# A change to a kernel

A Trainium2 kernel in raw Bass. Each change is traced through the code before it is run; then its result is given, and at the end why.

## The inputs

From the reference program:

~~~python
D_MODEL = 2048
BATCH = 1
SEQ = 256
DEPTH = 1
HEAD_DIM = 128
N_HEADS = D_MODEL // HEAD_DIM
MIX_W = N_HEADS * HEAD_DIM
A_HEADS = 3 * N_HEADS // 8
C_HEADS = N_HEADS // 4
B_HEADS = N_HEADS - A_HEADS - C_HEADS
A_W = A_HEADS * HEAD_DIM
B_W = B_HEADS * HEAD_DIM
C_W = C_HEADS * HEAD_DIM
DIL_PATTERNS = ((128, 1), (512, 4), (2048, 16))
BAND_BLK = 128
NSA_KV = 2
NSA_GROUP = B_HEADS // NSA_KV
KV_W = NSA_KV * HEAD_DIM
CMP_LEN = 32
CMP_STRIDE = 16
SLC_LEN = 64
SLC_TOPN = 8
NSA_WINDOW = 512
FORCE = 1e4
MOBA_BLK = 256
MOBA_TOPK = 3
GATHER_QBLK = 16
REL_BUCKETS = 32
REL_MAX_DIST = 1024
PEER_HEADS = 8
PEER_NKEYS = 128
PEER_EXPERTS = PEER_NKEYS * PEER_NKEYS
PEER_DQ = 256
PEER_TOPK = 16
PEER_TOKBLK = 128
PLE_DIM = 256
EPS = 1e-6
PROJ_SPLITS = (A_W, A_W, A_W, B_W, KV_W, KV_W, KV_W, KV_W, KV_W, KV_W, 3 * B_HEADS, C_W, C_W, C_W)
PROJ_COLS = sum(PROJ_SPLITS)
PROJ_BOUNDS = tuple(int(c) for c in np.cumsum(PROJ_SPLITS)[:-1])
_drawn_inputs = setup_inputs
def setup_inputs(seed: int = 0) -> dict:
    key = jax.random.key(seed)
    k = jax.random.split(key, 20)
    f32 = jnp.float32
    def nrm(kk, shape, scale):
        return jax.random.normal(kk, shape, f32) * scale
    return {
        'x': nrm(k[0], (BATCH, SEQ, D_MODEL), 1.0),
        'p': nrm(k[1], (DEPTH, BATCH, SEQ, PLE_DIM), 1.0),
        'ln_mix': 1.0 + nrm(k[2], (DEPTH, D_MODEL), 0.02),
        'w_in': nrm(k[3], (DEPTH, D_MODEL, PROJ_COLS), D_MODEL ** -0.5),
        'cmp_wk': nrm(k[4], (DEPTH, CMP_LEN, HEAD_DIM, HEAD_DIM), (CMP_LEN * HEAD_DIM) ** -0.5),
        'cmp_wv': nrm(k[5], (DEPTH, CMP_LEN, HEAD_DIM, HEAD_DIM), (CMP_LEN * HEAD_DIM) ** -0.5),
        'cmp_pos': nrm(k[6], (DEPTH, CMP_LEN, HEAD_DIM), 0.1),
        'out_norm': 1.0 + nrm(k[7], (DEPTH, MIX_W), 0.02),
        'w_out': nrm(k[8], (DEPTH, MIX_W, D_MODEL), MIX_W ** -0.5),
        'rel_bias': nrm(k[9], (REL_BUCKETS, N_HEADS), 0.5),
        'ln_ffn': 1.0 + nrm(k[10], (DEPTH, D_MODEL), 0.02),
        'peer_wq': nrm(k[11], (DEPTH, D_MODEL, PEER_HEADS * PEER_DQ), D_MODEL ** -0.5),
        'peer_keys': nrm(k[12], (DEPTH, PEER_HEADS, 2, PEER_NKEYS, PEER_DQ // 2), (PEER_DQ // 2) ** -0.5),
        'peer_u': nrm(k[13], (DEPTH, PEER_EXPERTS, D_MODEL), D_MODEL ** -0.5),
        'peer_v': nrm(k[14], (DEPTH, PEER_EXPERTS, D_MODEL), PEER_HEADS ** -0.5),
        'ln_ple': 1.0 + nrm(k[15], (DEPTH, D_MODEL), 0.02),
        'ple_gate': nrm(k[16], (DEPTH, D_MODEL, D_MODEL), D_MODEL ** -0.5),
        'ple_proj': nrm(k[17], (DEPTH, PLE_DIM, D_MODEL), PLE_DIM ** -0.5),
        'ln_final': 1.0 + nrm(k[18], (D_MODEL,), 0.02),
    }
def setup_inputs(seed=0):
    import zlib
    import numpy as np
    out = dict(_drawn_inputs(seed))
    spreads = {}
    factors = {'out_norm': 2.83, 'ln_ffn': 8.617, 'ln_ple': 64.0, 'ln_final': 8.126}
    for name, (base, spread) in spreads.items():
        noise = np.random.default_rng([zlib.crc32(name.encode()), seed]).standard_normal(out[name].shape)
        drawn = base * np.exp(spread * noise) if base else spread * noise
        out[name] = __import__('jax').numpy.asarray(drawn.astype(out[name].dtype))
    for name, factor in factors.items():
        out[name] = (out[name] * factor).astype(out[name].dtype)
    return out
~~~

## The kernel

This version passes the check below. Parts that the changes do not touch are left out, as marked.

~~~python
import math
import numpy as np
import concourse.bass as bass
from concourse import mybir
SEQ, D, HD = 256, 2048, 128
P = 128
TT = SEQ // P
KT = D // P
A_H, B_H, C_H, KV = 6, 6, 4, 2
NH = A_H + B_H + C_H
GROUP = B_H // KV
GATES = 3 * B_H
# ... lines 13 to 15 left out
PEER_H, NKEYS, TOPK = 8, 128, 16
# ... lines 17 to 31 left out
IN_ORDER = [KC // 2, VC // 2, *range(QB // 2, KC // 2), KS // 2, VS // 2, KW // 2, VW // 2,
            *[(u + 2 * n) // 2 for n in range(A_H // 2) for u in (QA, KA, VA)],
            QC // 2, KCC // 2, QC // 2 + 1, KCC // 2 + 1, VCC // 2, VCC // 2 + 1]
AT_GROUP = {g: n for n, g in enumerate(IN_ORDER)}
PLAIN_GROUPS = 3
def accumulators():
    of_chunk, last_of_group, count = [], [], 0
    for n, g in enumerate(IN_ORDER):
        apart = int(n >= PLAIN_GROUPS and g not in V_GROUPS)
        of_chunk += [count, count + apart]
        count += 1 + apart
        last_of_group.append(count)
    return of_chunk, last_of_group
ACC_OF, EVACS = accumulators()
def by_unit(j):
    return j // 2 >= PLAIN_GROUPS and IN_ORDER[j // 2] not in V_GROUPS
UNIT_ORD = {j: n for n, j in enumerate(j for j in range(2 * len(IN_ORDER)) if by_unit(j))}
Q_UNIT = [*range(QA, QA + A_H), *range(QB, QB + B_H), *range(QC, QC + C_H)]
SQ_UNIT = [*range(KA, KA + A_H), *range(KS, KS + B_H), *range(KCC, KCC + C_H)]
CHUNK_K, CHUNK_C = 8, 256
XP, XK = 4, 4
HALVED = 3
WQ_K, WQ_RING = 8, 4
WQ_PER = KT // WQ_K
WQ_AHEAD = 4
RING = 4
GRING = 8
SIDE, SIDE_FROM = 8, 4
SLOTS = PEER_H * TOPK
# ... lines 61 to 67 stand in the diff
TOKB = 4
RLEN = 384
def bias_table():
    dist = 255 - np.arange(RLEN)
    d = np.maximum(dist, 0)
    exact = BUCKETS // 2
    logd = np.log(np.maximum(d, 1).astype(np.float32) / np.float32(exact))
    large = exact + (logd / np.float32(math.log(MAX_DIST / exact)) * np.float32(BUCKETS - exact)).astype(np.int32)
    bucket = np.where(d < exact, d, np.clip(large, exact, BUCKETS - 1))
    out = np.zeros((BUCKETS + 2, NH + RLEN), np.float32)
    out[BUCKETS, :A_H] = 1.0
    out[BUCKETS + 1, A_H:NH] = 1.0
    out[bucket, NH + np.arange(RLEN)] = 1.0
    count = (dist <= 128).astype(int) + (dist % 4 == 0) + (dist % 16 == 0)
    dilated = np.where((dist >= 0) & (count > 0), np.log(np.maximum(count, 1)), NEG)
    out[BUCKETS, NH:] = dilated
    out[BUCKETS + 1, NH:] = np.where(dist >= 0, 0.0, NEG)
    return out
def calls():
    out = []
    for h in range(B_H):
        g = h // GROUP
        out.append((QB + h, KS + g, VS + g, A_H + h, A_H + h, "full", 3 * h + 1, True, False))
        out.append((QB + h, KW + g, VW + g, A_H + h, A_H + h, "full", 3 * h + 2, False, False))
        out.append((QB + h, g, g, A_H + h, A_H + h, "cmp", 3 * h, False, True))
    for h in range(A_H):
        out.append((QA + h, KA + h, VA + h, h, h, "full", None, True, True))
# ... lines 95 to 109 left out
        self.before, self.per_turn = self.n, per_turn
# ... lines 111 to 114 left out
def build(nc, x, p, ln_mix, w_in, cmp_wk, cmp_wv, cmp_pos, out_norm, w_out, rel_bias, ln_ffn,
# ... lines 116 to 120 left out
    def at(name, offset, shape, dt=fp32):
        return nc.alloc_sbuf_tensor_at(name, shape, dt, offset=base + offset)
# ... lines 123 to 129 left out
    KB = 1024
# ... lines 131 to 152 left out
    wq_ahead = [at(f"wq_ahead{r}", (72, 88, 80, 96)[r] * KB, [P, WQ_K, CHUNK_C]) for r in range(WQ_AHEAD)]
    xf = at("xf", 136 * KB, [P, KT, SEQ])
    fsq = [at(f"fsq{b}", (168 + 2 * b) * KB, [P, TT, CHUNK_C]) for b in range(4)]
    qt = at("qt", 64 * KB, [P, 4, 2, SEQ])
    keyst = at("keyst", 190 * KB, [P, 2 * PEER_H, NKEYS])
    scores = at("scores", 168 * KB, [P, TT * PEER_H, 2, NKEYS])
    keys = at("keys", 176 * KB, [P, 2 * PEER_H, HD])
    pproj = [at(f"pproj{k}", (160, 32)[k] * KB, [P, D]) for k in range(PLE // P)]
    pp_made = at("pp_made", 56 * KB, [P, TT, D])
    ptile = at("ptile", 40 * KB, [P, TT, PLE])
    ptt = at("ptt", 42 * KB, [P, PLE // P, SEQ])
    spread = at("spread", 32 * KB, [P, TT, NKEYS, P])
    rows = [at(f"rows{r}", (96 + 8 * r) * KB, [P, D]) for r in range(GRING)]
    side_row = at("side_row", 160 * KB, [P, D])
    early_rows = [at(f"early_rows{r}", (72, 88, 80)[r] * KB, [P, D]) for r in range(3)] + rows[0:5]
    step0_rows, late_rows = 2 * rows[1:5], rows[5:8] + rows[0:5]
    HOTS = [2, 4]
    o_spread = [190 * KB, 160 * KB]
    tsl = [at("tsl0", 198 * KB, [P, 3, P]), at("tsl1", 201 * KB, [P, 3, P])]
    hots = [[at(f"hots_{t}_{b}", o_spread[t] + 4 * b * KB, [P, 2, TOKB, NKEYS]) for b in range(HOTS[t])] for t in range(TT)]
    hot1 = [[pair[:, 0, :, :] for pair in hots[t]] for t in range(TT)]
    hot2 = [[pair[:, 1, :, :] for pair in hots[t]] for t in range(TT)]
    vraw = [at(f"vraw{r}", 176 * KB + 4 * VDENSE * r, [P, VDENSE]) for r in range(VRING)]
    vlo = [at(f"vlo{r}", 176 * KB + 4 * VDENSE * r, [P, VDENSE], f32r) for r in range(VRING)]
    vhi = [at(f"vhi{b}", 160 * KB + 4 * VDENSE * b, [P, VDENSE], f32r) for b in range(2)]
    vrow = [at(f"vrow{r}", 16 * KB + 4 * VGATH * r, [P, VGATH]) for r in range(5)]
    vrow += [at(f"vrow{r}", 160 * KB + 8 * VDENSE + 4 * VGATH * (r - 5), [P, VGATH]) for r in (5, 6)]
# ... lines 180 to 185 stand in the diff
    sig = [at(f"sig{b}", (152 + 2 * b) * KB, [P, TT * CHUNK_C]) for b in range(2)]
    place, cursor = placer(172 * KB)
    wg = place("wg", [P, KT, GATES])
    wghi = place("wghi", [P, KT, GATES], f32r)
    wglo = place("wglo", [P, KT, GATES], f32r)
    tabl = place("tabl", [BUCKETS + 2, NH + RLEN])
    rvec = at("rvec", 152 * KB, [NH, RLEN])
    assert cursor[0] <= 184 * KB
    place, cursor = placer(188 * KB)
    vct = place("vct", [P, KV, NCMP])
    xcmp = place("xcmp", [P, 2, CMP_LEN, KV, NCMP])
    kct = place("kct", [P, KV, NCMP])
    gates = place("gates", [P, TT, GATES])
    ksb = place("ksb", [KV * NCMP, 2, HD])
    vcm = place("vcm", [P, KV, HD])
    assert cursor[0] <= 200 * KB, cursor[0]
    place, cursor = placer(184 * KB)
    s1 = place("s1", [P, 2, NKEYS])
    s2 = place("s2", [P, 2, NKEYS])
    cand = place("cand", [P, TOPK, TOPK])
    cand2 = place("cand2", [P, TOPK, TOPK])
    pick = place("pick", [P, 2, TOPK, TOPK])
    assert cursor[0] <= 190 * KB
    place, cursor = placer(200 * KB)
    ident = place("ident", [P, P])
    ones = place("ones", [P, P])
    posn = at("posn", 200 * KB + 1024, [CMP_LEN, HD])
# ... lines 213 to 244 left out
    vidx = [place(f"vidx{r}", [P, TT, VBODY // 2], i32) for r in range(2)]
# ... lines 246 to 251 left out
    v_blocks = [slice(sum(VCOLS[:b]), sum(VCOLS[:b + 1])) for b in range(VBLK)]
# ... lines 253 to 284 left out
    TURNS_BEFORE = {s: sum(TURNS[t] for t in stages[:n]) for n, s in enumerate(stages)}
# ... lines 286 to 311 left out
    v_landed = [sem(f"v_landed{r}") for r in range(VRING)]
    chi_ready, clo_ready, vhi_ready, vlo_ready = sem("chi_ready"), sem("clo_ready"), sem("vhi_ready"), sem("vlo_ready")
    v_hi_mm, v_lo_mm = sem("v_hi_products"), sem("v_lo_products")
# ... lines 315 to 326 left out
    CALLS = calls()
# ... lines 328 to 339 left out
    for c, call in enumerate(CALLS):
        if call[7]:
            HEAD_ORD[call[4]] = len(HEAD_ORD)
    LAST = {c: call[4] for c, call in enumerate(CALLS) if call[8]}
# ... lines 344 to 354 left out
    def dots_through(s):
        return (SIDE_FROM * TOPK + (TOPK - 1) * (s - SIDE_FROM)) if not isinstance(s, int) or s >= SIDE_FROM else s * TOPK
# ... lines 357 to 363 left out
    V_TURNS = NKEYS // VBODY
    WIDE_TURNS = 3
    WIDE_BANKS = {"out": [(0, 1), (4, 5)], "gate": [(0, 1), (3, 4)]}
# ... lines 367 to 381 left out
    with block:
        @block.sync
        def _(sp):
# ... lines 385 to 392 left out
            def stream(stage, ngroups, after=None, between=None):
# ... lines 394 to 396 left out
                def turn(i, peeled, narrow=False):
                    for r in range(RING):
# ... lines 399 to 405 left out
                        if narrow:
                            sp.dma_start(raw[r][:, :, :], view[:, r % 2, :, bass.ds(col, CHUNK_C)])\
                                .then_inc(landed[r], 16)
                        else:
                            sp.dma_start(wide(raw[r]), wide_view[:, r, :, bass.ds(2 * i * CHUNK_C, 2 * CHUNK_C)])\
# ... lines 411 to 414 left out
                if stage == "gate":
                    sp.wait_ge(clo_ready, NKEYS)
# ... lines 417 to 476 left out
            def v_load(c, r):
                sp.dma_start(vraw[r % VRING][:, :], vview[:, bass.ds(c, 1), :]
                             .rearrange("q o d -> q (o d)")).then_inc(v_landed[r % VRING], 16)
            for c in range(VBODY):
                if c >= VRING:
                    sp.wait_ge(v_lo_mm, c - VRING + 1)
                v_load(c, c)
            with sp.Fori(1, V_TURNS) as i:
                for r in range(VBODY):
                    sp.wait_ge(v_lo_mm, VBODY * i + r - VRING + 1)
                    v_load(VBODY * i + r, r)
            sp.wait_ge(clo_ready, NKEYS - VRING)
# ... lines 489 to 497 left out
        def _(pool):
# ... lines 499 to 513 left out
            for n, g in enumerate((ln_ffn, ln_ple)):
                pool.dma_start(gainn[n * KT:(n + 1) * KT, :], g[0].rearrange("(k q) -> k q", q=P)).then_inc(small_in, 16)
            def split_first_lo(stage):
                pool.wait_ge(hi_ready[stage], 1)
                pool.tensor_tensor(wlo[0][:, :, :], raw[0][:, :, :], whi[0][:, :, :].bitcast(fp32), ALU.subtract)\
# ... lines 519 to 525 left out
            for kv, unit in ((0, KC), (1, VC)):
                for g in range(KV):
                    a = pr[:, unit + g, :]
                    win = bass.AP(tensor=a.tensor, offset=a.offset, ap=[a.ap[0], [1, CMP_LEN], [CMP_STRIDE, NCMP]])
# ... lines 530 to 535 left out
            tile1 = bass.AP(tensor=rdram.tensor, offset=P - 1, ap=[shift, heads, [1, SEQ]])
            tile0 = bass.AP(tensor=rdram.tensor, offset=SEQ - 1, ap=[shift, heads, [1, P]])
# ... lines 538 to 556 left out
            def unpack(s):
# ... lines 558 to 562 left out
                ps.did(pool.tensor_tensor(pick[:, :, :, :], bidxf[:, :, :, None].broadcast_to([P, 2, TOPK, TOPK]),
                                          iota[:, None, None, 0:TOPK].broadcast_to([P, 2, TOPK, TOPK]), ALU.subtract))
# ... lines 565 to 571 left out
            def name_experts(s, b):
                slots = bass.ds(s * TOPK, TOPK)
# ... lines 574 to 590 left out
            def side_fetch(s, b, row):
                pool.wait_ge(side_dotted, s - SIDE_FROM + 1)
                pool.nop(nofuse=True)
                pool.indirect_dma_start(row[:, :], None, peer_u[0],
                                        bass.IndirectOffsetOnAxis(ap=expert[b][:, SIDE:SIDE + 1], axis=0))\
# ... lines 596 to 602 left out
            def fetch(pairs, peeled, last=False, rings=2 * [late_rows], sides=2 * [None], before=None):
                for b in range(2):
# ... lines 605 to 609 left out
                    for k in range(TOPK):
                        slot = k % GRING
                        if before is not None and k in PIECES_AT:
                            side_product(s - 1, before[0], before[1], PIECES_AT.index(k))
                        if side is None or k != SIDE:
# ... lines 615 to 617 left out
                            elif side is not None:
# ... lines 619 to 624 left out
                            dst = ring[slot]
                            pool.indirect_dma_start(dst[:, :], None, peer_u[0],
                                                    bass.IndirectOffsetOnAxis(ap=expert[b][:, k:k + 1], axis=0))\
                                .then_inc(fetched[slot], 16)
                        if side is not None and k == SIDE_AT:
# ... lines 630 to 656 left out
            def v_index(i, half):
                pool.tensor_copy(vidx[half][:, :, :], by_tile[:, :, bass.ds(VBODY * i + half * VBODY // 2, VBODY // 2)])\
                    .then_inc(vidx_ready, 1)
            def v_fetch(i, half, first=False, last=False):
                idx, count = vidx[half], VBODY // 2
                c0 = VBODY * i + half * count
                pool.wait_ge(vidx_ready, 2 * i + half + 1)
                pool.nop(nofuse=True)
                for j in range(TT * count):
                    if first and j in FIRST_OVER_HOTS:
                        pool.wait_ge(hot2_ready, SPREADS)
                        pool.wait_ge(spread_sb[1], SPREADS)
                    if not first and j % TT == 0:
                        pool.wait_ge(v_used, TT * c0 + j + TT - VROWS)
                        pool.nop(nofuse=True)
                    pool.indirect_dma_start(vrow[j][:, :], None, v_gathered,
                                            bass.IndirectOffsetOnAxis(ap=idx[:, j % TT, j // TT:j // TT + 1], axis=0))\
# ... lines 674 to 677 left out
            def weigh_hots(i, m):
# ... lines 679 to 681 left out
                pool.tensor_tensor(hot2[1][m][:, :, :], hot2[1][m][:, :, :],
                                   tsl[1][:, 2, bass.ds(TOKB * q, TOKB)][:, :, None].broadcast_to([P, TOKB, NKEYS]),
# ... lines 684 to 692 left out
            v_fetch(0, 0, first=True)
            v_fetch(0, 1)
            with pool.Fori(1, V_TURNS - 1) as i:
                v_fetch(i, 0)
                v_fetch(i, 1)
            v_fetch(V_TURNS - 1, 0, last=True)
            v_fetch(V_TURNS - 1, 1, last=True)
            pool.wait_ge(clo_ready, NKEYS)
# ... lines 701 to 708 left out
        def _(act):
# ... lines 710 to 714 left out
            def half_high(c):
# ... lines 716 to 720 left out
                act.copy(whi[n % 2][:, ks, :], raw[n][:, ks, :]).then_inc(hi_ready["in"], 1)
            def split_hi(stage, turn, r, peeled):
# ... lines 723 to 725 left out
                act.copy(whi[r % 2][:, :, :], raw[r][:, :, :]).then_inc(hi_ready[stage], 1)
# ... lines 727 to 752 left out
            act.copy(zsum[0][:, 0:1], ones[:, 0:1]).then_inc(side_dotted, 1)
# ... lines 754 to 765 left out
            def gate_weights_hi():
                act.wait_ge(wg_in, 16)
                act.copy(wghi[:, :, :], wg[:, :, :]).then_inc(gate_split, 1)
# ... lines 769 to 778 left out
            def copy_low_product(j):
# ... lines 780 to 783 left out
                act.copy(pr[:, unit, :], in_bank(j)[:, SEQ:2 * SEQ]).then_inc(low_copied, 1)
# ... lines 785 to 793 left out
            def copy_pt(c):
# ... lines 795 to 798 left out
                act.copy(pts[c % 2][0:rows_, 0:w], bank[4][0:rows_, 0:w]).then_inc(s_pts, 1)
            def head_out(c):
                h = LAST[c]
                act.wait_ge(s_pv, c + 1)
                act.copy(pr[:, Q_UNIT[h], :], bank[6 + HEAD_ORD[h] % 2][:, 0:SEQ]).then_inc(s_ot, 1)
# ... lines 804 to 812 left out
            def y_high(n):
# ... lines 814 to 816 left out
                act.copy(xthi[:, a:b, :], heads(n, Q_UNIT)).then_inc(y_hi, 1)
# ... lines 818 to 868 left out
            def take_keys(n):
                act.wait_ge(kt_mm, n + 1)
                act.copy(keyst[:, 4 * n:4 * n + 4, :], bank[6 + n % 2][:, :].rearrange("p (a k) -> p a k", a=4))\
# ... lines 872 to 886 left out
            def take_queries(g):
# ... lines 888 to 890 left out
                act.copy(qt[:, g % 4, :, :], bank[g % 2][:, :].rearrange("p (u t) -> p u t", u=2)).then_inc(evac["wq"], 1)
# ... lines 892 to 904 left out
            def step_scores(s):
                act.wait_ge(s1_read, 4 * s)
                act.copy(s1[:, :, :], scores[:, bass.ds(s, 1), :, :].rearrange("p o c k -> p (o c) k"))\
                    .then_inc(s1_ready, 1)
            def copy_x(tt):
                act.copy(xps[tt][:, :], xn[:, tt, :]).then_inc(x_copied, 1)
# ... lines 911 to 917 left out
            def gelu(turn, b, side=None):
                s = 2 * turn + b
                if side is not None:
# ... lines 921 to 930 left out
            def first_tile_queries(g):
                act.wait_ge(first_queries, g + 1)
                act.copy(qt[:, g, :, 0:P], bank[g][:, 0:2 * P].rearrange("p (u t) -> p u t", u=2)).then_inc(first_sb, 1)
# ... lines 934 to 937 left out
            def second_tile_queries(g):
                act.wait_ge(mm_done["wq"], WQ_PER * (g + 1))
                act.copy(qt[:, g, :, P:SEQ], bank[3 - g][:, 0:2 * P].rearrange("p (u t) -> p u t", u=2))\
# ... lines 941 to 970 left out
            for k in range(PLE // P):
                act.wait_ge(pt2_mm, k + 1)
                act.copy(ptt[:, k, :], bank[2 + k][:, 0:SEQ]).then_inc(pt2_sb, 1)
            for n in range(8):
                act.wait_ge(pp_mm, n + 1)
                tt, cb = n // 4, n % 4
                act.copy(pp_made[:, tt, cb * 512:(cb + 1) * 512], bank[n % 2][:, :]).then_inc(pp_sb, 1)
# ... lines 978 to 982 left out
            def take_spread(tt, q, m):
                act.wait_ge(spread_mm[tt], q + 1)
                act.copy(spread[:, tt, :, bass.ds(TOKB * q, TOKB)].rearrange("p i t -> p t i"),
                         bank[SPREAD_BANK[m % HOTS[tt]]][:, :].rearrange("p (t i) -> p t i", t=TOKB)).then_inc(spread_sb[tt], 1)
            def tile0_hots(q, m, peeled):
# ... lines 988 to 990 left out
                for c in range(2):
                    for a in range(TOKB):
                        act.activation(h[c][:, a, :], iota[:, :], ACT.Abs, scale=-1.0,
                                       bias=tsl[0][:, c, bass.ds(TOKB * q + a, 1)]).then_inc(hot_dist, 1)
# ... lines 995 to 1000 left out
                for a in range(TOKB):
                    act.activation(h[1][:, a, :], h[1][:, a, :], ACT.Copy,
                                   scale=tsl[0][:, 2, bass.ds(TOKB * q + a, 1)]).then_inc(hot_ready, 1)
            def peer(i, spreading, last, first=False):
                for b in range(2):
# ... lines 1006 to 1009 left out
                    if spreading:
                        q = (2 * (i - HALF) + b) * PER_STEP
                        for m in range(PER_STEP):
                            tile0_hots(q + m, m, first and b == 0)
                            if m >= 1:
                                take_spread(0, q + m - 1, m - 1)
                        take_spread(0, q + PER_STEP - 1, PER_STEP - 1)
                    gelu(i, b, side=rows[7] if isinstance(i, int) and i == 2 else side_row)
            for i in range(2, HALF):
                peer(i, False, False)
            act.wait_ge(tsl_mm[0], 1)
            act.copy(tsl[0][:, :, :], bank[5][:, 0:3 * P].rearrange("p (a t) -> p a t", a=3)).then_inc(tsl_sb[0], 1)
            act.wait_ge(pp_out, 16)
            act.wait_ge(tsl_sb[0], 1)
            peer(HALF, True, False, first=True)
            with act.Fori(HALF + 1, PAIRS - 1) as i:
                peer(i, True, False)
            peer(PAIRS - 1, True, True)
            act.wait_ge(tsl_mm[1], 1)
            act.copy(tsl[1][:, :, :], bank[5][:, 0:3 * P].rearrange("p (a t) -> p a t", a=3)).then_inc(tsl_sb[1], 1)
            with act.Fori(0, SPREADS // 4) as i:
                for m in range(4):
                    take_spread(1, 4 * i + m, m)
            act.wait_ge(spread_sb[1], SPREADS)
            def v_halves(i, r, peeled=False):
                c = VBODY * i + r
                if not (peeled and r < 2):
                    act.wait_ge(v_lo_mm, c - 1)
                act.copy(chi[r % 2][:, :, :], spread[:, :, bass.ds(c, 1), :].rearrange("p a o t -> p a (o t)"))\
                    .then_inc(chi_ready, 1)
                act.wait_ge(v_landed[r % VRING], 16 * (VBODY // VRING * i + r // VRING + 1))
# ... lines 1041 to 1051 stand in the diff
            act.wait_ge(small_sb, 3)
            for n, blk in enumerate(T_BLOCKS):
                for j in range(2):
                    act.wait_ge(tr_done["ple"], 2 * n + j + 1)
                    for u in range(2):
                        k = 4 * blk + 2 * j + u
                        act.activation(xthi[:, k, :], bank[T_BANKS[n % 2][j]][:, u * SEQ:(u + 1) * SEQ], ACT.Copy,
                                       scale=gaint[:, 1, k:k + 1]).then_inc(tr_hi["ple"], 1)
            act.wait_ge(v_used, TT * SLOTS)
            act.wait_ge(sums_added, TT * VBLK)
            for tt in range(TT):
                act.activation(squares[:, tt, :], hres[:, tt, :], ACT.Square, accum_out=ssq[:, tt:tt + 1])\
                    .then_inc(norm_sq["ple"], 1)
            act.wait_ge(norm_root["ple"], 1)
            act.activation(rstd[:, :], ssq[:, :], ACT.Sqrt).then_inc(norm_root["ple"], 1)
            act.wait_ge(norm_done["ple"], 1)
            def group_squares(group):
                cols = bass.ds(group * CHUNK_C, CHUNK_C)
                for tt in range(TT):
                    act.activation(squares[:, tt, cols], hres[:, tt, cols], ACT.Square,
                                   accum_out=ssqs[:, tt, bass.ds(group, 1)]).then_inc(ple_sq, 1)
            def sigmoid_out(group, parity):
                act.wait_ge(mm_done["gate"], products_for(group))
                first = isinstance(group, int) and group == 0
                if not first:
                    act.wait_ge(ple_added, group)
                for tt in range(TT):
                    cols = slice(tt * CHUNK_C, (tt + 1) * CHUNK_C)
                    act.activation(sig[parity][:, cols], group_sum("gate", group)[:, tt, :], ACT.Sigmoid, scale=rstd[:, tt:tt + 1])\
                        .then_inc(evac["gate"], 1)
                if not first:
# ... lines 1083 to 1107 left out
        def _(dve):
# ... lines 1109 to 1113 left out
            def take_lo(c):
                for k in range(c * XK, (c + 1) * XK):
                    dve.wait_ge(tr_hi["mix"], k + 1)
                    dve.scalar_tensor_tensor(out=xtlo[:, k, :], in0=xraw[:, k, :], scalar=gmix[:, k:k + 1],
                                             in1=xthi[:, k, :].bitcast(fp32), op0=ALU.mult, op1=ALU.subtract)\
                        .then_inc(tr_lo["mix"], 1)
            def half_low(c):
# ... lines 1121 to 1123 left out
                dve.tensor_tensor(wlo[n % 2][:, ks, :], raw[n][:, ks, :], whi[n % 2][:, ks, :].bitcast(fp32), ALU.subtract)\
# ... lines 1125 to 1161 left out
            def small_copies():
# ... lines 1163 to 1170 left out
                dve.tensor_tensor(wglo[:, :, :], wg[:, :, :], wghi[:, :, :].bitcast(fp32), ALU.subtract)\
                    .then_inc(gate_split, 1)
            def in_lo(n):
                dve.wait_ge(hi_ready["in"], in_split(n + 1))
                dve.tensor_tensor(wlo[n % 2][:, :, :], raw[n % RING][:, :, :], whi[n % 2][:, :, :].bitcast(fp32),
                                  ALU.subtract).then_inc(lo_ready["in"], 1)
# ... lines 1177 to 1195 left out
            def normalise(c):
# ... lines 1197 to 1201 left out
                if gate is not None:
# ... lines 1203 to 1225 left out
            def y_both(n):
# ... lines 1227 to 1231 left out
                dve.tensor_tensor(xtlo[:, a:b, :], heads(n, Q_UNIT), xthi[:, a:b, :].bitcast(fp32),
                                  ALU.subtract).then_inc(y_lo, 1)
            def y_low(n):
                a, b = GROUPS[n]
                dve.wait_ge(y_hi, (2, 1).index(n) + 1)
                dve.tensor_tensor(xtlo[:, a:b, :], heads(n, Q_UNIT), xthi[:, a:b, :].bitcast(fp32),
                                  ALU.subtract).then_inc(y_lo, 1)
            def out_lo(j):
                dve.wait_ge(hi_ready["out"], j + 1)
                dve.tensor_tensor(wlo[j % 2][:, :, :], raw[j % RING][:, :, :], whi[j % 2][:, :, :].bitcast(fp32),
                                  ALU.subtract).then_inc(lo_ready["out"], 1)
            dve.wait_ge(const_ready, 4)
            for j in range(IN_CHUNKS):
# ... lines 1245 to 1281 left out
                if j == CMP_TR_AT[0]:
                    dve.wait_ge(cmp_tr, 1)
                    for kv, dst in enumerate((kct, vct)):
                        dve.tensor_copy(dst[:, :, :], bank[4][:, kv * P:kv * P + KV * NCMP]
# ... lines 1286 to 1305 left out
            def add_mixer(group, parity):
                dve.wait_ge(mm_done["out"], products_for(group))
                if isinstance(group, int) and group == 0:
                    dve.wait_ge(x_in, 32)
                cols = bass.ds(group * CHUNK_C, CHUNK_C)
# ... lines 1311 to 1363 left out
            def tile1_hots(i, m, peeled):
# ... lines 1365 to 1367 left out
                dve.tensor_tensor(hots[1][m][:, :, :, :], iotap[:, None, None, :].broadcast_to([P, 2, TOKB, NKEYS]),
                                  tsl[1][:, 0:2, bass.ds(TOKB * q, TOKB)][:, :, :, None]
                                  .broadcast_to([P, 2, TOKB, NKEYS]), ALU.is_equal).then_inc(hot2_ready, 1)
            def coefficients(s, b):
# ... lines 1372 to 1375 left out
                dve.scalar_tensor_tensor(out=slot_coef[:, bass.ds(s * TOPK, TOPK)], in0=gel[b][:, :],
                                         scalar=gsum[b][:, :], in1=gexp[b][:, :], op0=ALU.mult, op1=ALU.mult)\
                    .then_inc(coef_ready, 1)
            def peer_step(turn, b, tt, first=False, last=False, ring=late_rows):
                s = 2 * turn + b
                side = not isinstance(s, int) or s >= SIDE_FROM
                for k in range(TOPK):
# ... lines 1383 to 1389 left out
                    if k == 4 and not first:
# ... lines 1391 to 1448 left out
            peer_step(0, 0, 0, first=True, ring=step0_rows)
# ... lines 1450 to 1466 left out
            dve.wait_ge(eaten, dots_through(PEER_STEPS))
            st.did(dve.tensor_copy(iotap[:, :], iota[:, :]))
            st.wait()
            dve.wait_ge(tsl_sb[1], 1)
            for m in range(4):
                tile1_hots(0, m, True)
            with dve.Fori(1, SPREADS // 4) as i:
                for m in range(4):
                    tile1_hots(i, m, False)
            dve.wait_ge(spread_sb[1], SPREADS)
            def use_v_row(i, r, tt, peeled):
                n = TT * r + tt
                dve.wait_ge(fetched[n % VROWS], 16 * (U_FETCHES[n % VROWS] + TT * VBODY // VROWS * i + n // VROWS + 1))
                if not (peeled and r == 0):
                    dve.wait_ge(v_used, TT * VBODY * i + n - TT + 1)
                dve.scalar_tensor_tensor(out=hres[:, tt, 0:VGATH], in0=vrow[n % VROWS][:, :],
                                         scalar=slot_coef[:, bass.ds(VBODY * i + r + tt * SLOTS, 1)],
                                         in1=hres[:, tt, 0:VGATH], op0=ALU.mult, op1=ALU.add).then_inc(v_used, 1)
            def v_lows(i, r, peeled=False):
                c = VBODY * i + r
                dve.wait_ge(chi_ready, c + 1)
                if not (peeled and r < 2):
                    dve.wait_ge(v_hi_mm, c - 1)
                dve.tensor_tensor(clo[r % 2][:, :, :], spread[:, :, bass.ds(c, 1), :].rearrange("p a o t -> p a (o t)"),
                                  chi[r % 2][:, :, :].bitcast(fp32), ALU.subtract).then_inc(clo_ready, 1)
                use_v_row(i, r, 0, peeled)
                dve.wait_ge(vhi_ready, c + 1)
# ... lines 1494 to 1504 stand in the diff
                    cols = hres[:, tt, VGATH + v_blocks[b].start:VGATH + v_blocks[b].stop]
                    dve.tensor_tensor(cols, cols, bank[tt * VBLK + VBLK - 1 - b][:, 0:VCOLS[b]], ALU.add)\
                        .then_inc(sums_added, 1)
            dve.wait_ge(small_sb, 3)
            for n, blk in enumerate(T_BLOCKS):
                for j in range(2):
                    for u in range(2):
                        k = 4 * blk + 2 * j + u
                        dve.wait_ge(tr_hi["ple"], 4 * n + 2 * j + 2)
                        dve.scalar_tensor_tensor(out=xtlo[:, k, :], in0=bank[T_BANKS[n % 2][j]][:, u * SEQ:(u + 1) * SEQ],
                                                 scalar=gaint[:, 1, k:k + 1], in1=xthi[:, k, :].bitcast(fp32),
                                                 op0=ALU.mult, op1=ALU.subtract).then_inc(tr_lo["ple"], 1)
            def ple_root():
                dve.wait_ge(norm_sq["ple"], TT)
                dve.tensor_scalar(ssq[:, :], ssq[:, :], 1.0 / D, EPS, ALU.mult, ALU.add).then_inc(norm_root["ple"], 1)
                dve.wait_ge(norm_root["ple"], 2)
                dve.reciprocal(rstd[:, :], rstd[:, :]).then_inc(norm_done["ple"], 1)
            def add_ple(group, parity):
                dve.wait_ge(evac["gate"], TT * group + TT)
                cols = bass.ds(group * CHUNK_C, CHUNK_C)
                g = sig[parity][:, :].rearrange("p (t c) -> p t c", t=TT)
                st.did(dve.tensor_tensor(g, g, pp[:, :, cols], ALU.mult))
                st.wait()
                dve.tensor_tensor(hres[:, :, cols], hres[:, :, cols], g, ALU.add).then_inc(ple_added, 1)
            def run_gate():
                stage = "gate"
                def split_lo(i, r):
                    dve.wait_ge(hi_ready[stage], RING * i + r + 1)
                    dve.tensor_tensor(wlo[r % 2][:, :, :], raw[r][:, :, :], whi[r % 2][:, :, :].bitcast(fp32),
                                      ALU.subtract).then_inc(lo_ready[stage], 1)
# ... lines 1535 to 1582 left out
        def _(pe):
            def wide_chunk(stage, i, r):
# ... lines 1585 to 1589 left out
                hi, lo = wide(whi[r % 2]), wide(wlo[r % 2])
                for k in range(CHUNK_K // 2):
                    kk = r * CHUNK_K // 2 + k
                    for u in range(TT):
                        cols = slice(u * P, (u + 1) * P)
                        dst = bank[WIDE_BANKS[stage][i % 2][u]][:, :]
                        parts = [(xthi[:, kk, cols], hi[:, k, :]), (xthi[:, kk, cols], lo[:, k, :]),
                                 (xtlo[:, kk, cols], hi[:, k, :])]
                        for n, (a, b) in enumerate(parts):
                            last = pe.matmul(dst, a, b, start=kk == 0 and n == 0, stop=kk == KT - 1 and n == 2)
                last.then_inc(mm_done[stage], 1)
            def chunk(stage, i, r):
# ... lines 1602 to 1605 left out
                for k in range(CHUNK_K):
                    kk = r % 2 * CHUNK_K + k
                    for u in range(2):
# ... lines 1609 to 1611 left out
                        hi, lo = whi[r % 2], wlo[r % 2]
                        dst = acc[:, u * SEQ:(u + 1) * SEQ]
                        parts = [(xthi[:, kk, cols], hi[:, k, :]), (xthi[:, kk, cols], lo[:, k, :]),
                                 (xtlo[:, kk, cols], hi[:, k, :])]
                        for n, (a, b) in enumerate(parts):
                            last = pe.matmul(dst, a, b, start=start and n == 0, stop=stop and n == 2,
# ... lines 1618 to 1635 left out
            def in_chunk(j):
                n, half = j // 2, j % 2
                g, acc, hi, lo = IN_ORDER[n], in_bank(j), whi[j % 2], wlo[j % 2]
# ... lines 1639 to 1644 left out
                if by_unit(j):
                    hi, lo = unit_weights(hi), unit_weights(lo)
                    for k in range(KT):
                        pe.matmul(acc.rearrange("p (a t) -> p a t", a=2), hi[:, k, :], xt2[:, :, k, :], start=k == 0,
                                  stop=False, skip_group_check=True)
                        last = pe.matmul(acc[:, 0:SEQ], lo[:, k, :], xthi[:, k, :], start=False, stop=k == KT - 1,
# ... lines 1651 to 1653 left out
                for k in range(CHUNK_K):
# ... lines 1655 to 1661 left out
                    for u in range(2):
                        cols = slice(u * P, (u + 1) * P)
                        if g in V_GROUPS:
                            parts = [(xthi[:, kk, cols], hi[:, k, :]), (xthi[:, kk, cols], lo[:, k, :]),
                                     (xtlo[:, kk, cols], hi[:, k, :])]
                        else:
                            parts = [(hi[:, k, cols], xthi[:, kk, :]), (hi[:, k, cols], xtlo[:, kk, :]),
                                     (lo[:, k, cols], xthi[:, kk, :])]
                        for m, (a, b) in enumerate(parts):
# ... lines 1671 to 1674 left out
            def gate_products():
                pe.wait_ge(gate_split, 2)
                pe.wait_ge(r_made, 2)
                for k in range(KT):
                    for n, (a, b) in enumerate([(wghi, xthi), (wghi, xtlo), (wglo, xthi)]):
# ... lines 1680 to 1726 left out
            def score(c):
# ... lines 1728 to 1730 left out
                dst = bank[2 + c % 2]
# ... lines 1732 to 1736 left out
                if kind == "full":
                    pe.matmul(dst[:, 0:P], pr[:, q, 0:P], pr[:, k, 0:P], start=True, stop=True)
                    last = pe.matmul(dst[:, P:RLEN], pr[:, q, P:SEQ], pr[:, k, :], start=True, stop=True)
                else:
                    pe.matmul(dst[:, 0:NCMP0], pr[:, q, 0:P], kct[:, k, 0:NCMP0], start=True, stop=True)
                    last = pe.matmul(dst[:, NCMP0:NCMP0 + NCMP], pr[:, q, P:SEQ], kct[:, k, :], start=True, stop=True)
                last.then_inc(s_score, 1)
            def transpose_probs(c):
# ... lines 1745 to 1748 left out
                dst, pr_ = bank[4], pb[c % 3]
                if kind == "full":
                    for n in range(3):
                        last = pe.transpose(dst[:, n * P:(n + 1) * P], pr_[:, n * P:(n + 1) * P], ident[:, :])
                else:
                    pe.transpose(dst[0:NCMP0, 0:P], pr_[:, 0:NCMP0], ident[:, :])
                    last = pe.transpose(dst[0:NCMP, P:SEQ], pr_[:, NCMP0:NCMP0 + NCMP], ident[:, :])
                last.then_inc(s_pt, 1)
            def values(c):
                _, _, v, _, h, kind, _, first, final = CALLS[c]
# ... lines 1759 to 1764 left out
                if first and n >= 2:
                    pe.wait_ge(s_ot, n - 1)
                dst, pt = bank[6 + n % 2], pts[c % 2]
                if kind == "full":
                    pe.matmul(dst[:, 0:SEQ], pr[:, v, 0:P], pt[:, 0:SEQ], start=first, stop=False,
                              skip_group_check=True)
                    last = pe.matmul(dst[:, P:SEQ], pr[:, v, P:SEQ], pt[:, SEQ:RLEN], start=False, stop=final,
                                     skip_group_check=True)
                else:
                    pe.matmul(dst[:, 0:P], vcm[0:NCMP0, v, :], pt[0:NCMP0, 0:P], start=False, stop=False,
                              skip_group_check=True)
                    last = pe.matmul(dst[:, P:SEQ], vcm[0:NCMP, v, :], pt[0:NCMP, P:SEQ], start=False, stop=final,
# ... lines 1777 to 1922 left out
                                     pproj[k][:, cb * 512:(cb + 1) * 512], start=k == 0, stop=k == PLE // P - 1)
                last.then_inc(pp_mm, 1)
            def transpose_slots(tt):
                pe.wait_ge(coef_ready, (tt + 1) * PEER_H)
                cols = slice(tt * SLOTS, (tt + 1) * SLOTS)
                for a, src in enumerate((slot_idx[:, 0, cols], slot_idx[:, 1, cols], slot_coef[:, cols])):
                    last = pe.transpose(bank[5][:, a * P:(a + 1) * P], src, ident[:, :])
                last.then_inc(tsl_mm[tt], 1)
            def spread_group(tt, i, m, peeled):
                q = HOTS[tt] * i + m
                if tt == 0:
                    pe.wait_ge(hot_ready, (TOKB + 1) * (q + 1))
                else:
                    pe.wait_ge(hot2_ready, q + 1)
                    pe.wait_ge(weighted, q + 1)
                if not peeled:
                    pe.wait_ge(spread_sb[tt], q + 1 - HOTS[tt])
                for a in range(TOKB):
                    last = pe.matmul(bank[SPREAD_BANK[m]][:, a * P:(a + 1) * P], hot2[tt][m][:, a, :],
                                     hot1[tt][m][:, a, :], start=True, stop=True)
                last.then_inc(spread_mm[tt], 1)
            for tt in range(TT):
                transpose_slots(tt)
                for m in range(HOTS[tt]):
                    spread_group(tt, 0, m, True)
                with pe.Fori(1, SPREADS // HOTS[tt]) as i:
                    for m in range(HOTS[tt]):
# ... lines 1950 to 1972 stand in the diff
            for r in range(VBODY):
                v_products(0, r, first=r == 0)
            with pe.Fori(1, V_TURNS - 1) as i:
                for r in range(VBODY):
                    v_products(i, r)
            for r in range(VBODY - 1):
                v_products(V_TURNS - 1, r)
            pe.wait_ge(vhi_ready, NKEYS)
# ... lines 1981 to 1991 stand in the diff
                if n == 0:
                    pe.wait_ge(v_used, TT * SLOTS)
                else:
                    pe.wait_ge(sums_added, TT * n)
                if n >= 2:
                    pe.wait_ge(tr_lo["ple"], 4 * (n - 1))
                for j in range(2):
                    for u in range(2):
                        k = 4 * blk + 2 * j + u
                        for tt in range(TT):
                            last = pe.transpose(bank[T_BANKS[n % 2][j]][:, u * SEQ + tt * P:u * SEQ + (tt + 1) * P],
                                                hres[:, tt, k * P:(k + 1) * P], ident[:, :])
                    last.then_inc(tr_done["ple"], 1)
            pe.wait_ge(sums_added, TT * VBLK)
            pe.wait_ge(tr_lo["ple"], KT // 2)
            for i in range(WIDE_TURNS):
                for r in range(RING):
                    wide_chunk("gate", i, r)
            for r in range(2):
                chunk("gate", WIDE_TURNS, r)
            for half in range(2):
                pe.wait_ge(lo_ready["gate"], RING * WIDE_TURNS + 3 + half)
                for u in range(TT):
                    for k in range(CHUNK_K):
                        for a, b in ((xthi, whi), (xthi, wlo), (xtlo, whi)):
                            last = pe.matmul(bank[4 + u][:, 0:SEQ], a[:, half * CHUNK_K + k, u * P:(u + 1) * P],
                                             b[half][:, k, :], start=half == 0 and k == 0 and a is xthi and b is whi,
                                             stop=half == 1 and k == CHUNK_K - 1 and a is xtlo)
# ... lines 2020 to 2059 left out
~~~

## The check

Each version is built for the chip and then run in the instruction-level simulator with its race detector on. The run must end, and the outputs must be finite and agree with the reference within bounds. A version can fail by a data race, a semaphore race, a deadlock, NaN or inf, wrong values, a read of memory that it has not written, or a refusal by the build. The simulator fills memory that was never written with NaN and refuses most reads of bytes that still belong to an earlier tile. The race detector takes semaphore waits and drains, with what follows from them, as order. Queue order serves between TensorE's matmuls and transposes, except in the row-tile case below; on another engine it does not order a compute instruction's write after an earlier compute instruction's read, whatever the distance. It also counts as data races, when nothing orders them, two engines on one PSUM bank and 32-partition quadrant, reads included; two matmuls from different row tiles of one tiling mode into one bank and quadrant; and two Pool instructions in which different Q7 cores both read or both write the same 16 partitions, the cores being counted from each operand's start partition. A wait on an engine's compute instruction covers its earlier compute instructions. Most reads of SBUF or PSUM bytes last written under another tensor's name are refused, padding included.

## Change 1, to the kernel above

~~~diff
--- before.py
+++ after.py
@@ -61,7 +61,7 @@
 VBLK = 3
 VGATH = 768
 VDENSE = D - VGATH
-VCOLS = [512, 512, 256]
+VCOLS = [448, 448, 384]
 VRING = 4
 VROWS = 8
 VBODY = 8
@@ -180,6 +180,8 @@
     o_halves = 176 * KB + 4 * VRING * VDENSE
     chi = [at(f"chi{b}", o_halves + b * KB, [P, TT, P], f32r) for b in range(2)]
     clo = [at(f"clo{b}", o_halves + (2 + b) * KB, [P, TT, P], f32r) for b in range(2)]
+    chi_pair = [at(f"chi_pair{b}", (32 + 2 * b) * KB, [P, TT, 2, P], f32r) for b in range(2)]
+    clo_pair = [at(f"clo_pair{b}", (96 + 2 * b) * KB, [P, TT, 2, P], f32r) for b in range(2)]
     assert 8 * VDENSE + 8 * VGATH <= 16 * KB and 4 * VRING * VDENSE + 4 * KB <= 24 * KB and 20 * VGATH <= 16 * KB
     pp = at("pp", 136 * KB, [P, TT, D])
     squares = at("squares", 160 * KB, [P, TT, D])
@@ -1041,11 +1043,23 @@
                 if not (peeled and r < 2):
                     act.wait_ge(v_hi_mm, c - 1)
                 act.copy(vhi[r % 2][:, :], vraw[r % VRING][:, :]).then_inc(vhi_ready, 1)
+            def chi_of_pair(i, r):
+                c = VBODY * i + r
+                act.wait_ge(v_lo_mm, c - 2)
+                act.copy(chi_pair[r // 2 % 2][:, :, :, :], spread[:, :, bass.ds(c, 2), :]).then_inc(chi_ready, 2)
+            def high_rows(i, r):
+                c = VBODY * i + r
+                act.wait_ge(v_landed[r % VRING], 16 * (VBODY // VRING * i + r // VRING + 1))
+                act.wait_ge(v_hi_mm, c - 1)
+                act.wait_ge(vlo_ready, c - 1)
+                act.copy(vhi[r % 2][:, :], vraw[r % VRING][:, :]).then_inc(vhi_ready, 1)
             for r in range(VBODY):
                 v_halves(0, r, True)
             with act.Fori(1, V_TURNS) as i:
-                for r in range(VBODY):
-                    v_halves(i, r)
+                for r in range(0, VBODY, 2):
+                    chi_of_pair(i, r)
+                    high_rows(i, r)
+                    high_rows(i, r + 1)
             act.wait_ge(clo_ready, NKEYS)
             for r in range(2):
                 split_hi("gate", 0, r, True)
@@ -1494,11 +1508,26 @@
                 dve.tensor_tensor(vlo[r % VRING][:, :], vraw[r % VRING][:, :], vhi[r % 2][:, :].bitcast(fp32),
                                   ALU.subtract).then_inc(vlo_ready, 1)
                 use_v_row(i, r, 1, peeled)
+            def low_rows(i, r):
+                c = VBODY * i + r
+                use_v_row(i, r, 0, False)
+                dve.wait_ge(vhi_ready, c + 1)
+                dve.tensor_tensor(vlo[r % VRING][:, :], vraw[r % VRING][:, :], vhi[r % 2][:, :].bitcast(fp32),
+                                  ALU.subtract).then_inc(vlo_ready, 1)
+                use_v_row(i, r, 1, False)
+            def clo_of_pair(i, r):
+                c = VBODY * i + r
+                dve.wait_ge(chi_ready, c + 2)
+                dve.wait_ge(v_hi_mm, c - 2)
+                dve.tensor_tensor(clo_pair[r // 2 % 2][:, :, :, :], spread[:, :, bass.ds(c, 2), :],
+                                  chi_pair[r // 2 % 2][:, :, :, :].bitcast(fp32), ALU.subtract).then_inc(clo_ready, 2)
             for r in range(VBODY):
                 v_lows(0, r, True)
             with dve.Fori(1, V_TURNS) as i:
-                for r in range(VBODY):
-                    v_lows(i, r)
+                for r in range(0, VBODY, 2):
+                    clo_of_pair(i, r)
+                    low_rows(i, r)
+                    low_rows(i, r + 1)
             for b in range(VBLK):
                 for tt in range(TT):
                     dve.wait_ge(v_final, TT * b + tt + 1)
@@ -1950,23 +1979,28 @@
                         spread_group(tt, i, m, False)
             def v_block(tt, b):
                 return bank[tt * VBLK + VBLK - 1 - b][:, 0:VCOLS[b]], v_blocks[b]
+            def halves_of(i, r):
+                if isinstance(i, int) and i == 0:
+                    return chi[r % 2][:, :, :], clo[r % 2][:, :, :]
+                return chi_pair[r // 2 % 2][:, :, r % 2, :], clo_pair[r // 2 % 2][:, :, r % 2, :]
             def v_products(i, r, first=False):
                 c = VBODY * i + r
+                hi, lo = halves_of(i, r)
                 pe.wait_ge(vhi_ready, c + 1)
-                for x in (chi[r % 2], clo[r % 2]):
-                    if x is clo[r % 2]:
+                for x in (hi, lo):
+                    if x is lo:
                         pe.wait_ge(clo_ready, c + 1)
                     for tt in range(TT):
                         for b in range(VBLK):
                             dst, cols = v_block(tt, b)
-                            last = pe.matmul(dst, x[:, tt, :], vhi[r % 2][:, cols], start=first and x is chi[0],
+                            last = pe.matmul(dst, x[:, tt, :], vhi[r % 2][:, cols], start=first and x is hi,
                                              stop=False, skip_group_check=True)
                 last.then_inc(v_hi_mm, 1)
                 pe.wait_ge(vlo_ready, c + 1)
                 for tt in range(TT):
                     for b in range(VBLK):
                         dst, cols = v_block(tt, b)
-                        last = pe.matmul(dst, chi[r % 2][:, tt, :], vlo[r % VRING][:, cols], start=False, stop=False,
+                        last = pe.matmul(dst, hi[:, tt, :], vlo[r % VRING][:, cols], start=False, stop=False,
                                          skip_group_check=True)
                 last.then_inc(v_lo_mm, 1)
             pe.wait_ge(spread_sb[1], SPREADS)
@@ -1981,11 +2015,12 @@
             pe.wait_ge(clo_ready, NKEYS)
             pe.wait_ge(vlo_ready, NKEYS)
             r = VBODY - 1
+            hi, lo = halves_of(V_TURNS - 1, r)
             for b in range(VBLK):
                 for tt in range(TT):
                     dst, cols = v_block(tt, b)
-                    for n, (x, v) in enumerate(((chi, vhi[r % 2]), (clo, vhi[r % 2]), (chi, vlo[r % VRING]))):
-                        last = pe.matmul(dst, x[r % 2][:, tt, :], v[:, cols], start=False, stop=n == 2,
+                    for n, (x, v) in enumerate(((hi, vhi[r % 2]), (lo, vhi[r % 2]), (hi, vlo[r % VRING]))):
+                        last = pe.matmul(dst, x[:, tt, :], v[:, cols], start=False, stop=n == 2,
                                          skip_group_check=True)
                     last.then_inc(v_final, 1)
             for n, blk in enumerate(T_BLOCKS):
~~~

### Trace

1. The diff, in order.
   - `VCOLS` goes from 512/512/256 to 448/448/384, which changes `v_blocks` and the matmul widths in banks 0 to 5.
   - `chi_pair` (32 and 34 KiB) and `clo_pair` (96 and 98 KiB) are new.
   - ScalarE turns 1 to 15 use `chi_of_pair` and `high_rows`, with `chi_ready` raised by 2.
   - VectorE turns 1 to 15 use `clo_of_pair` and `low_rows`, with `clo_ready` raised by 2.
   - TensorE picks its halves by `halves_of`, in `v_products` and in the final products.

2. Widths. 448 + 448 + 384 = 1280 = `VDENSE`. Each block is at most 512 fp32, so each fits one 2 KiB bank. The blocks end at columns 1216, 1664 and 2048. If `T_BLOCKS` ascends, transposes under `wait_ge(sums_added, TT * n)` need ends of at least 1024, 1536 and 2048 for n = 1, 2, 3, and these hold. The order of `T_BLOCKS` is left out, but the bank assignment is unchanged.

3. Addresses. `spread` starts at 32 KiB, and one (tt, c) row is 128 × 4 = 512 B. Tile 0 starts at 32 KiB and tile 1 at 96 KiB. `chi_pair0` covers tile 0 rows 0 to 3 and `chi_pair1` rows 4 to 7. `clo_pair` covers the same rows of tile 1. Each buffer is 2 × 2 × 128 × 4 = 2048 B, so neither pair overlaps itself.

4. Does the first pair overwrite unread `spread` rows? At c = 8 ScalarE waits `v_lo_mm` >= 6. TensorE reached that only after `clo_ready` >= 6, so both engines' reads of rows 0 to 5 are over. At c = 10 the wait is 8, so rows 4 to 7 are over. VectorE at c = 8 waits `chi_ready` >= 10 and `v_hi_mm` >= 6. The second leads back to `clo_ready` >= 6 and so orders VectorE's own reads before its write. At c = 10 the values are 12 and 8. Turns 1 onward read `spread` only from row 8 up, so no bytes are read under a stale name.

5. Is a pair buffer reused early? In a middle trip, c = 20 (i = 2, r = 4, buffer 0), the old content belongs to c = 16 and 17. `v_lo_mm` >= 18 covers TensorE's reads, and through `clo_ready` >= 18 it covers VectorE's read of `chi_pair0`. `clo_pair0` is read only by hi products, and `v_hi_mm` >= 18 covers them.

6. Does TensorE see a filled `chi_pair`? It waits `vhi_ready` >= c + 1. That increment comes from a ScalarE copy issued after `chi_of_pair`, and a wait on an engine's compute instruction covers its earlier compute instructions. For `lo` it waits `clo_ready` >= c + 1, which for c = 16 is met by the step from 16 to 18. The parity `r % 2` and buffer `r // 2 % 2` agree with the writers, and i = 15 selects the pairs. `x is hi` yields start only for the first row's hi loop.

7. `vhi` reuse. `high_rows` at c waits `v_hi_mm` >= c - 1 and `vlo_ready` >= c - 1. These are the two readers of row c - 2. The in-place `vlo` write follows `vhi_ready` >= c + 1, after ScalarE has read `vraw`.

8. Is there a cycle of waits? Chi for c = 8 needs products through 5, and clo for c = 8 needs hi products through 5. All of these depend only on turn 0. For c = 126 the needs are rows through 123, whose inputs were issued earlier. No cycle appears. The Trainium skill's overview says compute semaphores increment by 1. The two steps by 2 have one incrementing engine per semaphore, and every wait is met by one definite increment, so no ambiguous wait follows.

9. The end. `clo_ready` reaches 128 when the pair c = 126, 127 is split. That instruction waited for `v_hi_mm` >= 124 and for `chi_ready` >= 128, which ScalarE raised behind `v_lo_mm` >= 124, so TensorE may still have rows 124 to 127 ahead. `chi_pair0`, `chi_pair1`, `clo_pair0` and `clo_pair1` can then all be unread. Before the change, `clo_ready` = 128 meant that nothing inside 32 to 160 KiB was needed, since `chi` and `clo` lay from 196 KiB. Three engines rely on that: `if stage == "gate": sp.wait_ge(clo_ready, NKEYS)`, ScalarE's same wait before `split_hi("gate", 0, r, True)`, and Pool's. None was raised to cover `v_final`.

10. What do they write at 32 to 36 or 96 to 100 KiB? The allocations of `raw`, `whi`, `wlo`, `xthi` and `xtlo` are left out. `xthi` and `xtlo` in this stage are written behind `tr_done["ple"]`, which follows TensorE's products, so those would be harmless. `raw` (32 KiB), `whi` and `wlo` (16 KiB each), `xthi` and `xtlo` (16 KiB each) total 96 KiB. Below 32 KiB `vrow` is in use, `pp` begins at 136 KiB, and 160 to 200 KiB holds the row buffers.

11. Printed neighbours narrow this. `step0_rows` takes 104 to 136 KiB, `wq_ahead` takes 72 to 104 KiB, `xf` takes 136 to 152 KiB and `qt` takes 64 to 72 KiB. A ring of four 8 KiB query weight chunks beside them fits 32 to 64 KiB exactly, which points to `raw[0]` at 32 KiB. The `wq_ahead` order 72, 88, 80, 96 suggests alternating hi and lo halves there, with a lo half at 96 KiB. This is inference, since the defining lines are not printed.

12. Under that placement, the DMA into `raw[0]` is released by `clo_ready` while the final products still read `chi_pair1`, c = 127 at 34 KiB. The chain SP to VectorE to `v_hi_mm` says nothing of rows 126 and 127. The Trainium skill's overview page calls unsynchronised concurrent access to the same memory a real hazard.

13. Weighing. The pair protocol, widths and counts close. The open place is the hand-over from `clo_ready` to the gate stage. Its waits are unchanged while live operands moved into the area they release. The forecast is a data race between the first gate weight loads or splits and TensorE's last reads of the pair buffers. A pass would need only late-written buffers, or a gap, at 32 and 96 KiB.

Verdict before the run: it fails with a data race (chance of passing: 36 in 100).

### Result

The version passed the check. It also gave the right result on a Trainium2 chip.

## Why change 1 passed

A near version failed with a data race:

~~~text
RaceCondition: Single-core race (core 0)
WRITE(vhi0_129) without proper synchronization with prior op READ(vhi0_129) which is DVE instruction #1040, but this WRITE is only synchronized with DVE instructions through #1038.
Prior Instruction I-6989 : DVE TensorTensor wait:S[vhi_ready]>=7 out=[dt.float32r@vlo2_127_set:[[1280, 128], [1, 1280]]] in=[dt.float32@vraw2_123_set:[[1280, 128], [1, 1280]], dt.float32@vhi0_129_set:[[1280, 128], [1, 1280]]] op=AluOpType.subtract  update:S[vlo_ready]++1
[cut]
~~~

From that version to this one:

~~~diff
--- before.py
+++ after.py
@@ -1052,4 +1052,5 @@
                 act.wait_ge(v_landed[r % VRING], 16 * (VBODY // VRING * i + r // VRING + 1))
                 act.wait_ge(v_hi_mm, c - 1)
+                act.wait_ge(vlo_ready, c - 1)
                 act.copy(vhi[r % 2][:, :], vraw[r % VRING][:, :]).then_inc(vhi_ready, 1)
             for r in range(VBODY):
~~~

The narrowest place is the reuse of `vhi`. In the old loop, `act.wait_ge(v_lo_mm, c - 1)` stood before each row's chi copy. TensorE raises `v_lo_mm` for row c - 2 only after waiting for `vlo_ready` >= c - 1, so VectorE's read of `vhi` for row c - 2 was finished.

The pair form waits only for `v_lo_mm` >= c - 2. `act.wait_ge(v_hi_mm, c - 1)` covers row c - 2's hi products, which need that row's clo but not its vlo. The line `act.wait_ge(vlo_ready, c - 1)` restores the missing order.

The near version lacks that line. Its message names a VectorE subtract with `vhi_ready` >= 7, reading `vhi0` and writing `vlo2`, so the row is 6. The message as shown does not name the unordered instruction, but the next printed write of `vhi[0]` after that read is ScalarE's row 8 copy. That copy's `v_hi_mm` >= 7 reaches VectorE through `clo_ready` >= 7. In `v_lows`, the clo subtract comes two instructions before the vlo subtract, which matches #1038 against #1040. The new wait at c = 8 asks for `vlo_ready` >= 7, the increment of that very read.

The rule comes from the message and the stated check: a write must be ordered after another engine's earlier read.

The trace in hindsight. Steps 11 to 13 went wrong. Step 9 counted correctly that `clo_ready` = 128 now guarantees TensorE's products only through row 123. Step 11 then placed `raw[0]` at 32 KiB and a lo half at 96 KiB from neighbouring addresses, although no printed line places either. Steps 12 and 13 built the forecast on that guess. The detector reported no such race, so the passing version does not have this second fault as supposed; which placement or omitted wait keeps it apart is not printed.

The printed code supports only an open question there. Step 9 also overlooked the printed `sp.wait_ge(clo_ready, NKEYS - VRING)`, whose released work is left out.

Step 7 reached the protecting line and closed it correctly, but never compared it with the removed `v_lo_mm` >= c - 1, so it did not see that this was the decisive place. Step 8 left the new `vlo_ready` wait out of its cycle check. At c = 8 it needs only rows through 6, all in turn 0, so it adds no cycle there.

To carry over. When a per-row wait is loosened to a per-pair wait, list every buffer whose other readers it covered through a chain, and check that each still has a wait. An address that is not printed should stay an open question and not carry the forecast.
